# A change to a kernel

A Trainium2 kernel in raw Bass. Each change is traced through the code before it is run; then its result is given, and at the end why.

## The inputs

From the reference program:

~~~python
D_MODEL = 1024
BATCH = 1
SEQ = 256
DEPTH = 1
N_MIXERS = 3
N_HEADS = 16
HEAD_DIM = D_MODEL // N_HEADS
D_FF = 4 * D_MODEL
NORM_EPS = 1e-6
REL_BUCKETS = 32
REL_MAX_DIST = 128
MOBA_BLOCK = 256
MOBA_TOPK = 3
MOBA_Q_CHUNK = 16
A_IN_COLS = 3 * N_HEADS * HEAD_DIM
SWA_WINDOW = 128
SWA_BLOCK = 128
SWA_KV_HEADS = 2
SWA_GROUP = N_HEADS // SWA_KV_HEADS
B_IN_COLS = (N_HEADS + 2 * SWA_KV_HEADS) * HEAD_DIM
DSA_KV_RANK = D_MODEL // 4
DSA_IDX_HEADS = 8
DSA_IDX_DIM = 64
DSA_TOPK_MAX = 256
DSA_Q_CHUNK = 128
C_SPLITS = [N_HEADS * HEAD_DIM, DSA_KV_RANK, DSA_IDX_HEADS * DSA_IDX_DIM, DSA_IDX_DIM, DSA_IDX_HEADS]
C_IN_COLS = sum(C_SPLITS)
N_A = len(range(0, DEPTH, N_MIXERS))
N_B = len(range(1, DEPTH, N_MIXERS))
N_C = len(range(2, DEPTH, N_MIXERS))
kernel_name = "hybrid_moba_swa_dsa_trunk"
_drawn_inputs = setup_inputs
def setup_inputs(seed: int = 0) -> dict:
    key = jax.random.key(seed)
    ks = jax.random.split(key, 20)
    nrm = lambda k, shape, fan_in: jax.random.normal(k, shape, jnp.float32) * fan_in ** -0.5
    gain = lambda k, shape: 1.0 + 0.02 * jax.random.normal(k, shape, jnp.float32)
    D, HD = D_MODEL, N_HEADS * HEAD_DIM
    return {
        "x": jax.random.normal(ks[0], (BATCH, SEQ, D), jnp.float32),
        "rel_bias": 0.5 * jax.random.normal(ks[1], (REL_BUCKETS, N_HEADS), jnp.float32),
        "norm_mix": gain(ks[2], (DEPTH, D)),
        "norm_mlp": gain(ks[3], (DEPTH, D)),
        "mlp_up": nrm(ks[4], (DEPTH, D, D_FF), D),
        "mlp_down": nrm(ks[5], (DEPTH, D_FF, D), D_FF),
        "a_w_in": nrm(ks[6], (N_A, D, A_IN_COLS), D),
        "a_w_out": nrm(ks[7], (N_A, HD, D), HD),
        "b_w_in": nrm(ks[8], (N_B, D, B_IN_COLS), D),
        "b_sinks": 0.5 * jax.random.normal(ks[9], (N_B, N_HEADS), jnp.float32),
        "b_w_out": nrm(ks[10], (N_B, HD, D), HD),
        "c_w_in": nrm(ks[11], (N_C, D, C_IN_COLS), D),
        "c_kv_norm": gain(ks[12], (N_C, DSA_KV_RANK)),
        "c_w_uk": nrm(ks[13], (N_C, DSA_KV_RANK, N_HEADS, HEAD_DIM), DSA_KV_RANK),
        "c_w_uv": nrm(ks[14], (N_C, DSA_KV_RANK, N_HEADS, HEAD_DIM), DSA_KV_RANK),
        "c_w_out": nrm(ks[15], (N_C, HD, D), HD),
        "final_norm": gain(ks[16], (D,)),
    }
def setup_inputs(seed=0):
    import zlib
    import numpy as np
    out = dict(_drawn_inputs(seed))
    spreads = {}
    factors = {'norm_mix': 7.759, 'norm_mlp': 10.056, 'final_norm': 8.176}
    for name, (base, spread) in spreads.items():
        noise = np.random.default_rng([zlib.crc32(name.encode()), seed]).standard_normal(out[name].shape)
        drawn = base * np.exp(spread * noise) if base else spread * noise
        out[name] = __import__('jax').numpy.asarray(drawn.astype(out[name].dtype))
    for name, factor in factors.items():
        out[name] = (out[name] * factor).astype(out[name].dtype)
    return out
~~~

## The kernel

This version passes the check below. Parts that the changes do not touch are left out, as marked.

~~~python
from contextlib import ExitStack
import numpy as np
import concourse.bass as bass
from concourse import mybir
F32 = mybir.dt.float32
F32R = mybir.dt.float32r
ALU = mybir.AluOpType
ACT = mybir.ActivationFunctionType
P = 128
D = 1024
T = 256
TB = T // P
KB = D // P
HEADS = 16
DH = D // HEADS
PAIRS = HEADS // 2
F = 4 * D
CW = 256
CHUNKS_IN = D // CW
CHUNKS_OUT = D // CW
CHUNKS_UP = F // CW
CE = D * CW // P
HALF = CE // 2
SLOTS = 4
OUT0 = 3 * CHUNKS_IN
MLP0 = OUT0 + CHUNKS_OUT
WHOLE_MIX = 3
WHOLE = 1
SPLIT0 = 2 * (MLP0 - WHOLE)
PIECES = 4
FILL = 3
YT_FIRST = 5
ROOT = 1.0 / 32
assert ROOT * ROOT * D == 1.0
IN_PARTS = [(0, "v"), (0, "q"), (0, "k")] + [(c, part) for c in range(1, CHUNKS_IN) for part in "qkv"]
PART_BASE = {"q": 0, "k": D, "v": 2 * D}
BUCKETS = 32
MAX_DIST = 128
BV = P + T
EPS = 1e-6
MASKED = 3.0e38
SCALE = DH ** -0.5
HI, LO = 0, 1
# ... lines 44 to 49 left out
def build(nc, x, rel_bias, norm_mix, norm_mlp, mlp_up, mlp_down, w_in, w_out, final_norm,
# ... lines 51 to 57 left out
    bias_dram = nc.dram_tensor("bias_by_distance", [HEADS, BV], F32, kind="Internal").ap()
    with ExitStack() as ctx:
        def sb(name, shape, dt=F32):
            return ctx.enter_context(nc.sbuf_tensor(name, shape, dt))
        def sem(name):
            return ctx.enter_context(nc.semaphore(name))
        h_sb = sb("h_sb", [P, TB, D])
        y_sb = sb("y_sb", [P, TB, D])
        yT = sb("yT", [P, KB, 2, T], F32R)
        raw = sb("raw", [P, SLOTS, CE])
        w_hi = sb("w_hi", [P, SLOTS, CE], F32R)
        w_lo = sb("w_lo", [P, SLOTS, CE], F32R)
        qT = sb("qT", [P, 2, T])
        kT = sb("kT", [P, 2, T])
        v_sb = sb("v_sb", [P, 2, TB, CW])
        bias_sb = sb("bias_sb", [P, 4, T])
        probs = sb("probs", [P, 4, 3 * P])
        pT = sb("pT", [P, 4, 3 * P])
        oT = sb("oT", [P, PAIRS, 2, T], F32R)
        yF = sb("yF", [P, KB, T])
        warm = sb("warm", [P, 256])
        part = sb("part", [P, 2, T])
        z_sb = sb("z_sb", [P, 2, T])
        s_sb = sb("s_sb", [P, 2, T])
        hT = sb("hT", [P, 2, 2, 2, T], F32R)
        gain = sb("gain", [P, D])
# ... lines 84 to 86 left out
        ident = sb("ident", [P, P])
# ... lines 88 to 90 left out
        negmax = sb("negmax", [P, 4, TB])
        rowsum = sb("rowsum", [P, 4, TB])
        rinv = sb("rinv", [P, 4, TB])
        stat = sb("stat", [P, 6, 6])
        SS0, SS1, SS2, PART_VAR, SD, RSTD = range(6)
        MEAN, INV, INV_ROOT = SS2, RSTD, SD
        bank = [ctx.enter_context(nc.psum_tensor(f"bank{i}", [P, 512], F32)) for i in range(8)]
        UNIT = [0, 1]
        FIRST_UNIT = {"q": [0, 1], "k": [4, 5]}
        SCORE = [2, 3, 4, 5]
        VALUES = [6, 7]
        MIX = 2
        BIAS = 3
        IDLE = 7
        ACC = [[0, 1], [2, 3]]
        UP = [4, 5]
        NORM = [[4, 5], [6, 7]]
        SPREAD = [4, 5]
        FIRST = [[4, 4, 6, 6, 5, 5, 5, 5], [6, 6, 6, 6, 7, 7, 7, 7]]
# ... lines 110 to 114 left out
        gain_next, bias_loaded = sem("gain_next"), sem("bias_loaded")
# ... lines 116 to 121 left out
        hi_done, lo_done = sem("hi_done"), sem("lo_done")
# ... lines 123 to 126 left out
        unit_done, v_ready, part_done, qk_ready = sem("unit_done"), sem("v_ready"), sem("part_done"), sem("qk_ready")
        scores_done, biased, exp_done = sem("scores_done"), sem("biased"), sem("exp_done")
        rinv_done, normed = sem("rinv_done"), sem("normed")
        pt_done, pt_ready = sem("pt_done"), sem("pt_ready")
        pv_done, othi_done, ot_ready = sem("pv_done"), sem("othi_done"), sem("ot_ready")
# ... lines 132 to 140 left out
        def rows(slot_tensor, slot):
            return slot_tensor[:, slot, :].rearrange("p (k n) -> p k n", k=2)
        def yN(ks, tb):
            return y_sb[:, tb, :].rearrange("p (k n) -> p k n", k=KB)[:, ks, :]
        def unit_of(c, part):
            return 2 * IN_PARTS.index((c, part))
        def unit_bank(c, part, i):
            return bank[FIRST_UNIT[part][i] if c == 0 else UNIT[i]]
# ... lines 149 to 186 left out
        def _(pool):
# ... lines 188 to 194 left out
            for b in range(2):
                pool.wait_ge(yhi_done, b + 1)
                ks, tok = slice(4 * b, 4 * b + 4), slice(0, P)
                nc.gpsimd.tensor_tensor(yT[:, ks, LO, tok], yN(ks, 0), yT[:, ks, HI, tok].bitcast(F32),
                                        ALU.subtract).then_inc(ylo0_pool, 1)
            pool.wait_ge(bias_stored, 16)
            pool.wait_ge(raw_full[2], 16)
            def tiles(a):
                src = bass.AP(tensor=bias_dram.tensor, offset=bias_dram.offset + a * (4 * BV),
                              ap=[[1, P], [BV, 4], [1, T]])
                nc.gpsimd.dma_start(bias_sb[:], src).then_inc(bias_loaded, 16)
            tiles(0)
            for a in range(1, CHUNKS_IN):
                pool.wait_ge(biased, 4 * a)
                tiles(a)
                if a == 2:
                    nc.gpsimd.dma_start(gain[:], norm_mlp.partition_broadcast(P).rearrange("p a d -> p (a d)")
                                        ).then_inc(gain_next, 16)
            pool.wait_ge(y_done, 2 * TB)
            nc.gpsimd.dma_start(gain[:], final_norm.partition_broadcast(P)).then_inc(gain_next, 16)
        @block.tensor
        def _(pe):
# ... lines 217 to 266 left out
            def v_unit(c, tb):
                n = unit_of(c, "v")
                slot = n // 2 % SLOTS
                pe.wait_ge(lo_done, n + 2 - 2 * WHOLE)
                unit_free(n + tb)
                wh, wl = cols(w_hi, slot), cols(w_lo, slot)
                acc = bank[UNIT[tb]][:, 0:CW]
                tok = slice(tb * P, (tb + 1) * P)
                for k in range(KB):
                    mm(acc, yT[:, k, HI, tok], wh[:, k, :], start=(k == 0), stop=False)
                    mm(acc, yT[:, k, HI, tok], wl[:, k, :], start=False, stop=False)
                    last = mm(acc, yT[:, k, LO, tok], wh[:, k, :], start=False, stop=(k == KB - 1))
                last.then_inc(unit_done, 1)
            def qk_unit(c, part, i):
                n = unit_of(c, part)
                pe.wait_ge(lo_done, n + 2 - 2 * WHOLE)
                unit_free(n + i)
                wide(bank[UNIT[i]], n // 2 % SLOTS, i)
                narrow(bank[UNIT[i]], n // 2 % SLOTS, i).then_inc(unit_done, 1)
            def first_tile(part):
                n = unit_of(0, part)
                wh, wl = cols(w_hi, n // 2), cols(w_lo, n // 2)
                for i in range(2):
                    if part == "q":
                        unit_free(n + i)
                    for k in range(KB):
                        if i == 0 and k % 4 == 0:
                            pe.wait_ge(hi_done, n - 2 * WHOLE + k // 4 + 1)
                        if i == 0 and k % 4 == 0 and part == "q":
                            pe.wait_ge(ylo0_pool, k // 4 + 1)
                            pe.wait_ge(ylo_done, k // 4 + 1)
                        mm(unit_bank(0, part, i)[:], wh[:, k, i * P:(i + 1) * P], yT[:, k, :, :], start=(k == 0),
                           stop=False, skip_group_check=True)
                for i in range(2):
                    for k in range(KB):
                        if i == 0 and k % 4 == 0:
                            pe.wait_ge(lo_done, n - 2 * WHOLE + k // 4 + 1)
                        last = mm(unit_bank(0, part, i)[:, 0:T], wl[:, k, i * P:(i + 1) * P], yT[:, k, HI, :],
                                  start=False, stop=(k == KB - 1), skip_group_check=True)
                    last.then_inc(unit_done, 1)
            def wide(dst, slot, i):
                wh = cols(w_hi, slot)
                for k in range(KB):
                    mm(dst[:], wh[:, k, i * P:(i + 1) * P], yT[:, k, :, :], start=(k == 0), stop=False,
                       skip_group_check=True)
            def narrow(dst, slot, i):
                wl = cols(w_lo, slot)
                for k in range(KB):
# ... lines 315 to 317 left out
            def scores(a):
                for p in range(2):
                    pe.wait_ge(qk_ready, 4 * a + 3 + p)
                    heads = [(bank[SCORE[2 * p + h]], slice(h * DH, (h + 1) * DH)) for h in range(2)]
                    for dst, dims in heads:
                        mm(dst[:, 0:P], qT[dims, p, P:T], kT[dims, p, 0:P], start=True, stop=True)
                    for dst, dims in heads:
                        mm(dst[:, P:3 * P], qT[dims, p, 0:P], kT[dims, p, :], start=True, stop=True
                           ).then_inc(scores_done, 1)
            def probs_T(a, p):
                for h in range(2):
                    pe.wait_ge(normed, 4 * a + 2 * p + h + 1)
                    for b in range(3):
                        last = nc.tensor.transpose(bank[SCORE[2 * p + h]][:, (2 - b) * P:(3 - b) * P],
                                                   probs[:, 2 * p + h, b * P:(b + 1) * P], ident[:])
                    last.then_inc(pt_done, 1)
            def values(a):
                pe.wait_ge(v_ready, 2 * a + 2)
                if a:
                    pe.wait_ge(ot_ready, 2 * a)
                for p in range(2):
                    pe.wait_ge(pt_ready, 4 * a + 2 * p + 2)
                    heads = [(bank[VALUES[p]][h * DH:(h + 1) * DH, :], 2 * p + h,
                              slice((2 * p + h) * DH, (2 * p + h + 1) * DH)) for h in range(2)]
                    for dst, s, own in heads:
                        mm(dst[:, 0:T], v_sb[:, a % 2, 0, own], pT[:, s, P:3 * P], start=True, stop=False)
                    for dst, s, own in heads:
                        last = mm(dst[:, 0:P], v_sb[:, a % 2, 1, own], pT[:, s, 0:P], start=False, stop=True)
                    last.then_inc(pv_done, 1)
            def accumulate(lhs, slot, r, tb, start, stop, halves=(0, 1)):
                wh, wl = rows(w_hi, slot), rows(w_lo, slot)
                for l, w, first in ((HI, wh, start), (HI, wl, False), (LO, wh, False)):
# ... lines 350 to 352 left out
                return last
            def mix(tb, k):
                q = k // 2
                pe.wait_ge(lo_done, 2 * (OUT0 + q - WHOLE) + 2)
                pe.wait_ge(ot_ready, k + 1)
                last = accumulate(lambda l: oT[:, k, l, tb * P:(tb + 1) * P], q, k % 2, tb, k == 0, False)
                if tb == 1 and k % 2:
                    last.then_inc(wout_used, 1)
# ... lines 361 to 433 left out
            pe.wait_ge(tables_loaded, 32)
            mm(bank[BIAS][0:HEADS, 0:T], rel_sb[:], onehot_sb[:], start=True, stop=True).then_inc(bias_summed, 1)
            v_first(0)
            v_first(1)
            first_tile("q")
            first_tile("k")
            for c in range(1, CHUNKS_IN):
                a = c - 1
                qk_unit(c, "q", 0)
                if c == 1:
                    scores(0)
                qk_unit(c, "q", 1)
                qk_unit(c, "k", 0)
                if c == 1:
                    qk_unit(c, "k", 1)
                for p in range(2):
                    probs_T(a, p)
                if c > 1:
                    qk_unit(c, "k", 1)
                v_unit(c, 0)
                v_unit(c, 1)
                values(a)
                scores(c)
            a = CHUNKS_IN - 1
            pe.wait_ge(v_ready, TB * CHUNKS_IN)
            for k in range(5):
                mix(0, k)
            for p in range(2):
                probs_T(a, p)
            mix(0, 5)
            pe.wait_ge(pt_ready, 4 * a + 2)
            mix(1, 0)
            values(a)
            mix(1, 1)
            mix(1, 2)
# ... lines 469 to 495 left out
        def _(act):
# ... lines 497 to 502 left out
            def hi_tile(t, half):
                hi(t % SLOTS, half, 16 * (t // SLOTS + 1), (unit_done, 2 * (t - SLOTS) + 2) if t > SLOTS else None)
            def hi_mlp(f, par, down, half, used):
                hi(2 * par + down, half, 8 * (f - par) + 16 * (MLP0 // SLOTS + 1), used)
# ... lines 507 to 541 left out
            def v_scaled(tb):
                act.wait_ge(unit_done, tb + 1)
                act.wait_ge(rstd_done, tb + 1)
                nc.scalar.activation(v_sb[:, 0, tb, :], bank[UNIT[tb]][:, 0:CW], ACT.Copy,
                                     scale=stat[:, tb, RSTD:RSTD + 1]).then_inc(v_ready, 1)
            def v_copy(c, tb):
                act.wait_ge(unit_done, unit_of(c, "v") + tb + 1)
                nc.scalar.copy(v_sb[:, c % 2, tb, :], bank[UNIT[tb]][:, 0:CW]).then_inc(v_ready, 1)
            def qk_part(c, part_, i):
                act.wait_ge(unit_done, unit_of(c, part_) + i + 1)
                if (c, part_) in ((0, "k"), (1, "q")):
                    act.wait_ge(qk_ready, 2 * c + i + 1)
                nc.scalar.activation(part[:, i, :], unit_bank(c, part_, i)[:, T:2 * T], ACT.Copy,
                                     scale=-SCALE if part_ == "q" else 1.0).then_inc(part_done, 1)
            def softmax_exp(a, s):
                act.wait_ge(biased, 4 * a + s + 1)
                for tb, own in ((0, slice(0, P)), (1, slice(P, 3 * P))):
                    last = nc.scalar.activation(probs[:, s, own], probs[:, s, own], ACT.Exp,
                                                bias=negmax[:, s, tb:tb + 1], scale=-1.0,
                                                accum_out=rowsum[:, s, tb:tb + 1])
                last.then_inc(exp_done, 1)
            def out_hi(a, p):
                act.wait_ge(pv_done, 2 * a + p + 1)
                nc.scalar.copy(oT[:, 2 * a + p, HI, :], bank[VALUES[p]][:, T - 1::-1]).then_inc(othi_done, 1)
            def up_part(f, i):
                act.wait_ge(up_done, 2 * f + i + 1)
                nc.scalar.copy(part[:, i, :], bank[UP[i]][:, T:2 * T]).then_inc(upart_done, 1)
            def h_hi(f, par, i):
                act.wait_ge(s_done, 2 * f + i + 1)
                nc.scalar.copy(hT[:, par, i, HI, :], s_sb[:, i, :]).then_inc(hhi_done, 1)
            def step(f, par, first=False, last=False):
                if not first:
                    for half in range(2):
# ... lines 575 to 620 left out
            for c in range(1, CHUNKS_IN):
                a, t = c - 1, 3 * c + 3
                if c == 1:
                    qk_part(c, "q", 0)
                    hi_tile(t - 1, 1)
                softmax_exp(a, 0)
                softmax_exp(a, 1)
                if c == 1:
                    qk_part(c, "q", 1)
                softmax_exp(a, 2)
                if c > 1:
                    qk_part(c, "q", 0)
                softmax_exp(a, 3)
                if c > 1:
                    out_hi(a - 1, 0)
                    out_hi(a - 1, 1)
                hi_tile(t, 0)
                if c > 1:
                    qk_part(c, "q", 1)
                    hi_tile(t, 1)
                    hi_tile(t + 1, 0)
                qk_part(c, "k", 0)
                if c == 1:
                    hi_tile(t, 1)
                    hi_tile(t + 1, 0)
                hi_tile(t + 1, 1)
                qk_part(c, "k", 1)
                hi_tile(t + 2, 0)
                v_copy(c, 0)
                hi_tile(t + 2, 1)
                v_copy(c, 1)
            a = CHUNKS_IN - 1
            for head in range(4):
                softmax_exp(a, head)
            out_hi(a - 1, 0)
            out_hi(a - 1, 1)
            hi_tile(OUT0 + 3, 0)
            hi_tile(OUT0 + 3, 1)
            nc.scalar.preload_act_table(ACT.Sqrt)
            out_hi(a, 0)
            out_hi(a, 1)
# ... lines 662 to 699 left out
        def _(dve):
            v = nc.vector
            def f32(ap):
                return ap.bitcast(F32)
# ... lines 704 to 708 left out
            def lo_tile(t, half):
                lo(t % SLOTS, half, 2 * (t - WHOLE) + half)
# ... lines 711 to 784 left out
            def qk_sum(c, part_, i):
                dve.wait_ge(part_done, 4 * c + 2 * (part_ == "k") + i + 1)
                dst = qT[:, i, ::-1] if part_ == "q" else kT[:, i, :]
                v.scalar_tensor_tensor(dst, unit_bank(c, part_, i)[:, 0:T], -SCALE if part_ == "q" else 1.0, part[:, i, :],
                                       ALU.mult, ALU.add).then_inc(qk_ready, 1)
            def add_bias(a, s):
                if s == 0:
                    dve.wait_ge(bias_loaded, a * 16 + 16)
                dve.wait_ge(scores_done, 4 * a + s + 1)
                for tb, own, bias in ((0, slice(0, P), slice(P, T)), (1, slice(P, 3 * P), slice(0, T))):
                    last = v.tensor_tensor_reduce(probs[:, s, own], bank[SCORE[s]][:, own], bias_sb[:, s, bias],
                                                  1.0, MASKED, ALU.add, ALU.min,
                                                  negmax[:, s, tb:tb + 1])
                last.then_inc(biased, 1)
            def pT_copy(a, s):
                dve.wait_ge(pt_done, 4 * a + s + 1)
                v.tensor_copy(pT[:, s, :], bank[SCORE[s]][:, 0:3 * P]).then_inc(pt_ready, 1)
            def sum_inverse(a, s):
                dve.wait_ge(exp_done, 4 * a + s + 1)
                v.reciprocal(rinv[:, s, :], rowsum[:, s, :]).then_inc(rinv_done, 1)
            def normalise(a, s):
                dve.wait_ge(rinv_done, 4 * a + s + 1)
                for tb, own in ((0, slice(0, P)), (1, slice(P, 3 * P))):
                    last = v.tensor_scalar(probs[:, s, own], probs[:, s, own], rinv[:, s, tb:tb + 1], None, ALU.mult)
                last.then_inc(normed, 1)
            def softmax(a, unit=None):
                add_bias(a, 0)
                add_bias(a, 1)
                if unit is not None:
                    qk_sum(unit, "q", 0)
                sum_inverse(a, 0)
                add_bias(a, 2)
                normalise(a, 0)
                sum_inverse(a, 1)
                add_bias(a, 3)
                normalise(a, 1)
            def softmax_rest(a):
                sum_inverse(a, 2)
                sum_inverse(a, 3)
                normalise(a, 2)
                normalise(a, 3)
            def out_lo(a, p):
                dve.wait_ge(othi_done, 2 * a + p + 1)
                v.tensor_tensor(oT[:, 2 * a + p, LO, :], bank[VALUES[p]][:, T - 1::-1],
                                f32(oT[:, 2 * a + p, HI, :]), ALU.subtract).then_inc(ot_ready, 1)
            def residual(tb, c):
                dve.wait_ge(mix_done, 2 * tb + c + 1)
                own = slice(c * 512, (c + 1) * 512)
                v.tensor_tensor(h_sb[:, tb, own], bank[ACC[tb][c]][:], h_sb[:, tb, own], ALU.add).then_inc(h_done, 1)
            def up_sum(f, i):
                dve.wait_ge(upart_done, 2 * f + i + 1)
                v.tensor_tensor(z_sb[:, i, :], bank[UP[i]][:, 0:T], part[:, i, :], ALU.add).then_inc(z_done, 1)
                dve.wait_ge(z_done, 2 * f + i + 1)
                v.scalar_tensor_tensor(s_sb[:, i, :], z_sb[:, i, :], 0.0, z_sb[:, i, :], ALU.max, ALU.mult
# ... lines 839 to 886 left out
            for c in range(1, CHUNKS_IN):
                a, t = c - 1, 3 * c + 3
                if c == 1:
                    softmax(a, c)
                    qk_sum(c, "q", 1)
                    softmax_rest(a)
                    lo_tile(t - 1, 1)
                    qk_sum(c, "k", 0)
                    lo_tile(t, 0)
                    qk_sum(c, "k", 1)
                    for s in range(4):
                        pT_copy(a, s)
                    lo_tile(t, 1)
                    lo_tile(t + 1, 0)
                else:
                    softmax(a)
                    qk_sum(c, "q", 0)
                    softmax_rest(a)
                    out_lo(a - 1, 0)
                    out_lo(a - 1, 1)
                    lo_tile(t, 0)
                    qk_sum(c, "q", 1)
                    lo_tile(t, 1)
                    qk_sum(c, "k", 0)
                    lo_tile(t + 1, 0)
                    for s in range(4):
                        pT_copy(a, s)
                    qk_sum(c, "k", 1)
                lo_tile(t + 1, 1)
                lo_tile(t + 2, 0)
                lo_tile(t + 2, 1)
            a = CHUNKS_IN - 1
            softmax(a)
            softmax_rest(a)
            out_lo(a - 1, 0)
            out_lo(a - 1, 1)
            lo_tile(OUT0 + 3, 0)
            for s in range(4):
                pT_copy(a, s)
            lo_tile(OUT0 + 3, 1)
            out_lo(a, 0)
            out_lo(a, 1)
# ... lines 929 to 968 left out
_INS = ["x", "rel_bias", "norm_mix", "norm_mlp", "mlp_up", "mlp_down", "a_w_in", "a_w_out", "final_norm"]
def kernel(**inputs):
# ... lines 971 to 974 left out
    for name, a in [(n, np.ascontiguousarray(inputs[n])) for n in _INS] + list(shape_constants().items()):
        arrays[f"in_{name}_dram"] = a
        args.append(nc.dram_tensor(f"in_{name}_dram", a.shape, mybir.dt.from_np(a.dtype), kind="ExternalInput").ap())
    out = nc.dram_tensor("out_0_dram", (1, T, D), F32, kind="ExternalOutput").ap()
# ... lines 979 to 982 left out
~~~

## The check

Each version is built for the chip and then run in the instruction-level simulator with its race detector on. The run must end, and the outputs must be finite and agree with the reference within bounds. A version can fail by a data race, a semaphore race, a deadlock, NaN or inf, wrong values, a read of memory that it has not written, or a refusal by the build. The simulator fills memory that was never written with NaN and refuses most reads of bytes that still belong to an earlier tile. The race detector takes semaphore waits and drains, with what follows from them, as order. Queue order serves between TensorE's matmuls and transposes, except in the row-tile case below; on another engine it does not order a compute instruction's write after an earlier compute instruction's read, whatever the distance. It also counts as data races, when nothing orders them, two engines on one PSUM bank and 32-partition quadrant, reads included; two matmuls from different row tiles of one tiling mode into one bank and quadrant; and two Pool instructions in which different Q7 cores both read or both write the same 16 partitions, the cores being counted from each operand's start partition. A wait on an engine's compute instruction covers its earlier compute instructions. Most reads of SBUF or PSUM bytes last written under another tensor's name are refused, padding included.

## Change 1, to the kernel above

~~~diff
--- before.py
+++ after.py
@@ -32,7 +32,11 @@
 YT_FIRST = 5
 ROOT = 1.0 / 32
 assert ROOT * ROOT * D == 1.0
-IN_PARTS = [(0, "v"), (0, "q"), (0, "k")] + [(c, part) for c in range(1, CHUNKS_IN) for part in "qkv"]
+IN_PARTS = [(0, "v"), (0, "q"), (0, "k"), (1, "q"), (1, "k"), (1, "v"),
+            (2, "q"), (2, "k"), (3, "q"), (3, "k"), (2, "v"), (3, "v")]
+GROUPS = CHUNKS_IN // 2
+GP = PAIRS // GROUPS
+GH = 2 * GP
 PART_BASE = {"q": 0, "k": D, "v": 2 * D}
 BUCKETS = 32
 MAX_DIST = 128
@@ -67,19 +71,16 @@
         raw = sb("raw", [P, SLOTS, CE])
         w_hi = sb("w_hi", [P, SLOTS, CE], F32R)
         w_lo = sb("w_lo", [P, SLOTS, CE], F32R)
-        qT = sb("qT", [P, 2, T])
-        kT = sb("kT", [P, 2, T])
-        v_sb = sb("v_sb", [P, 2, TB, CW])
-        bias_sb = sb("bias_sb", [P, 4, T])
-        probs = sb("probs", [P, 4, 3 * P])
-        pT = sb("pT", [P, 4, 3 * P])
+        qT = sb("qT", [P, 2, 2, T])
+        kT = sb("kT", [P, 2, 2, T])
+        v_sb = sb("v_sb", [P, TB, 2, CW])
+        bias_sb = sb("bias_sb", [P, GH, T])
+        probs_all = sb("probs", [P, GH * 3 * P])
+        probs = probs_all[:].rearrange("p (s n) -> p s n", s=GH)
+        yF = probs_all[:, 0:KB * T].rearrange("p (k t) -> p k t", k=KB)
         oT = sb("oT", [P, PAIRS, 2, T], F32R)
-        yF = sb("yF", [P, KB, T])
         warm = sb("warm", [P, 256])
         part = sb("part", [P, 2, T])
-        z_sb = sb("z_sb", [P, 2, T])
-        s_sb = sb("s_sb", [P, 2, T])
-        hT = sb("hT", [P, 2, 2, 2, T], F32R)
         gain = sb("gain", [P, D])
         squares = sb("squares", [P, 2, 512])
         mix_rows = sb("mix_rows", [KB, P])
@@ -88,17 +89,24 @@
         onehot_sb = sb("onehot_sb", [BUCKETS, T])
         bv_sb = sb("bv_sb", [HEADS, BV])
         rel_sb = sb("rel_sb", [BUCKETS, HEADS])
-        negmax = sb("negmax", [P, 4, TB])
-        rowsum = sb("rowsum", [P, 4, TB])
-        rinv = sb("rinv", [P, 4, TB])
+        negmax = sb("negmax", [P, GH, TB])
+        rowsum = sb("rowsum", [P, GH, TB])
+        rinv = sb("rinv", [P, GH, TB])
         stat = sb("stat", [P, 6, 6])
+        with nc.sbuf_tensor("pT", [P, GH * 3 * P], F32) as pt_all:
+            pt_main = pt_all[:, 0:4 * 512].rearrange("p (m n) -> p m n", m=4)
+            pt_ex = pt_all[:, 4 * 512:6 * 512].rearrange("p (m n) -> p m n", m=2)
+        hT = sb("hT", [P, 2, 2, 2, T], F32R)
+        z_sb = sb("z_sb", [P, 2, T])
+        s_sb = sb("s_sb", [P, 2, T])
         SS0, SS1, SS2, PART_VAR, SD, RSTD = range(6)
         MEAN, INV, INV_ROOT = SS2, RSTD, SD
         bank = [ctx.enter_context(nc.psum_tensor(f"bank{i}", [P, 512], F32)) for i in range(8)]
         UNIT = [0, 1]
         FIRST_UNIT = {"q": [0, 1], "k": [4, 5]}
-        SCORE = [2, 3, 4, 5]
-        VALUES = [6, 7]
+        MAIN = [2, 3, 4, 5]
+        EXTRA = [6, 7]
+        VALUES = [[0, 1], [6, 7]]
         MIX = 2
         BIAS = 3
         IDLE = 7
@@ -127,7 +135,7 @@
         unit_done, v_ready, part_done, qk_ready = sem("unit_done"), sem("v_ready"), sem("part_done"), sem("qk_ready")
         scores_done, biased, exp_done = sem("scores_done"), sem("biased"), sem("exp_done")
         rinv_done, normed = sem("rinv_done"), sem("normed")
-        pt_done, pt_ready = sem("pt_done"), sem("pt_ready")
+        pt_done, pt_ready, px_ready = sem("pt_done"), sem("pt_ready"), sem("px_ready")
         pv_done, othi_done, ot_ready = sem("pv_done"), sem("othi_done"), sem("ot_ready")
         mix_done, wout_used, h_done = sem("mix_done"), sem("wout_used"), sem("h_done")
         up_done, upart_done, z_done = sem("up_done"), sem("upart_done"), sem("z_done")
@@ -202,14 +210,15 @@
             def tiles(a):
                 src = bass.AP(tensor=bias_dram.tensor, offset=bias_dram.offset + a * (4 * BV),
                               ap=[[1, P], [BV, 4], [1, T]])
-                nc.gpsimd.dma_start(bias_sb[:], src).then_inc(bias_loaded, 16)
+                nc.gpsimd.dma_start(bias_sb[:, a % 2 * 4:a % 2 * 4 + 4, :], src).then_inc(bias_loaded, 16)
             tiles(0)
-            for a in range(1, CHUNKS_IN):
-                pool.wait_ge(biased, 4 * a)
-                tiles(a)
-                if a == 2:
-                    nc.gpsimd.dma_start(gain[:], norm_mlp.partition_broadcast(P).rearrange("p a d -> p (a d)")
-                                        ).then_inc(gain_next, 16)
+            tiles(1)
+            pool.wait_ge(biased, 4)
+            tiles(2)
+            nc.gpsimd.dma_start(gain[:], norm_mlp.partition_broadcast(P).rearrange("p a d -> p (a d)")
+                                ).then_inc(gain_next, 16)
+            pool.wait_ge(biased, GH)
+            tiles(3)
             pool.wait_ge(y_done, 2 * TB)
             nc.gpsimd.dma_start(gain[:], final_norm.partition_broadcast(P)).then_inc(gain_next, 16)
         @block.tensor
@@ -315,35 +324,62 @@
                     last = mm(dst[:, 0:T], wl[:, k, i * P:(i + 1) * P], yT[:, k, HI, :], start=False,
                               stop=(k == KB - 1), skip_group_check=True)
                 return last
-            def scores(a):
-                for p in range(2):
-                    pe.wait_ge(qk_ready, 4 * a + 3 + p)
-                    heads = [(bank[SCORE[2 * p + h]], slice(h * DH, (h + 1) * DH)) for h in range(2)]
-                    for dst, dims in heads:
-                        mm(dst[:, 0:P], qT[dims, p, P:T], kT[dims, p, 0:P], start=True, stop=True)
-                    for dst, dims in heads:
-                        mm(dst[:, P:3 * P], qT[dims, p, 0:P], kT[dims, p, :], start=True, stop=True
+            def v_wide(tb):
+                n = unit_of(2, "v")
+                slot = n // 2 % SLOTS
+                pe.wait_ge(lo_done, n + 4 - 2 * WHOLE)
+                pe.wait_ge(ot_ready, 2 * tb + 2)
+                def both(slots, k):
+                    return slots[:, slot:slot + 2, :].rearrange("p s (k n) -> p s k n", k=KB)[:, :, k, :]
+                acc = bank[UNIT[tb]][:].rearrange("p (s n) -> p s n", s=2)
+                tok = slice(tb * P, (tb + 1) * P)
+                for k in range(KB):
+                    mm(acc, yT[:, k, HI, tok], both(w_hi, k), start=(k == 0), stop=False)
+                    mm(acc, yT[:, k, HI, tok], both(w_lo, k), start=False, stop=False)
+                    last = mm(acc, yT[:, k, LO, tok], both(w_hi, k), start=False, stop=(k == KB - 1))
+                last.then_inc(unit_done, 1 + 2 * tb)
+            def scores(g):
+                for p in range(GP):
+                    c, i = 2 * g + p // 2, p % 2
+                    pe.wait_ge(qk_ready, 4 * c + 3 + i)
+                    if g == 0 and p == 0:
+                        pe.wait_ge(qk_ready, 4)
+                    heads = [(bank[EXTRA[h]][:, p * P:(p + 1) * P],
+                              bank[MAIN[h + 2 * (p // 2)]][:, p % 2 * T:p % 2 * T + T],
+                              slice(h * DH, (h + 1) * DH)) for h in range(2)]
+                    for extra, main, dims in heads:
+                        mm(extra, qT[dims, c % 2, i, P:T], kT[dims, c % 2, i, 0:P], start=True, stop=True)
+                    for extra, main, dims in heads:
+                        mm(main, qT[dims, c % 2, i, 0:P], kT[dims, c % 2, i, :], start=True, stop=True
                            ).then_inc(scores_done, 1)
-            def probs_T(a, p):
-                for h in range(2):
-                    pe.wait_ge(normed, 4 * a + 2 * p + h + 1)
-                    for b in range(3):
-                        last = nc.tensor.transpose(bank[SCORE[2 * p + h]][:, (2 - b) * P:(3 - b) * P],
-                                                   probs[:, 2 * p + h, b * P:(b + 1) * P], ident[:])
-                    last.then_inc(pt_done, 1)
-            def values(a):
-                pe.wait_ge(v_ready, 2 * a + 2)
-                if a:
-                    pe.wait_ge(ot_ready, 2 * a)
-                for p in range(2):
-                    pe.wait_ge(pt_ready, 4 * a + 2 * p + 2)
-                    heads = [(bank[VALUES[p]][h * DH:(h + 1) * DH, :], 2 * p + h,
-                              slice((2 * p + h) * DH, (2 * p + h + 1) * DH)) for h in range(2)]
-                    for dst, s, own in heads:
-                        mm(dst[:, 0:T], v_sb[:, a % 2, 0, own], pT[:, s, P:3 * P], start=True, stop=False)
-                    for dst, s, own in heads:
-                        last = mm(dst[:, 0:P], v_sb[:, a % 2, 1, own], pT[:, s, 0:P], start=False, stop=True)
-                    last.then_inc(pv_done, 1)
+            def probs_T(g, j):
+                pe.wait_ge(normed, GH * g + j + 1)
+                if j == 0:
+                    pe.wait_ge(biased, GH * (g + 1))
+                main = bank[MAIN[j // 2]][:, j % 2 * T:j % 2 * T + T]
+                extra = bank[EXTRA[j // 4]][:, j % 4 * P:(j % 4 + 1) * P]
+                for b, dst in ((0, main[:, P:T]), (1, main[:, 0:P]), (2, extra)):
+                    last = nc.tensor.transpose(dst, probs[:, j, b * P:(b + 1) * P], ident[:])
+                last.then_inc(pt_done, 1)
+            def values(g):
+                pe.wait_ge(v_ready, 4 + 2 * g)
+                for p in range(GP):
+                    if g == 0 and p % 2 == 0:
+                        pe.wait_ge(qk_ready, 4 * CHUNKS_IN - 1 + p // 2)
+                    pe.wait_ge(pt_ready, GP * g + p + 1)
+                    if p % 2 == 0:
+                        pe.wait_ge(px_ready, 2 * g + p // 2 + 1)
+                    out = bank[VALUES[g][p // 2]][:, p % 2 * T:p % 2 * T + T]
+                    heads = [(out[h * DH:(h + 1) * DH, :], pt_main[:, p, h * T:(h + 1) * T],
+                              pt_ex[:, p // 2, (p % 2 * 2 + h) * P:(p % 2 * 2 + h + 1) * P],
+                              slice((p % 2 * 2 + h) * DH, (p % 2 * 2 + h + 1) * DH)) for h in range(2)]
+                    for dst, main, extra, own in heads:
+                        mm(dst, v_sb[:, 0, p // 2, own], main, start=True, stop=False, skip_group_check=True)
+                    for dst, main, extra, own in heads:
+                        last = mm(dst[:, 0:P], v_sb[:, 1, p // 2, own], extra, start=False, stop=True,
+                                  skip_group_check=True)
+                    if p % 2:
+                        last.then_inc(pv_done, 1)
             def accumulate(lhs, slot, r, tb, start, stop, halves=(0, 1)):
                 wh, wl = rows(w_hi, slot), rows(w_lo, slot)
                 for l, w, first in ((HI, wh, start), (HI, wl, False), (LO, wh, False)):
@@ -437,35 +473,41 @@
             v_first(1)
             first_tile("q")
             first_tile("k")
-            for c in range(1, CHUNKS_IN):
-                a = c - 1
-                qk_unit(c, "q", 0)
-                if c == 1:
-                    scores(0)
-                qk_unit(c, "q", 1)
-                qk_unit(c, "k", 0)
-                if c == 1:
-                    qk_unit(c, "k", 1)
-                for p in range(2):
-                    probs_T(a, p)
-                if c > 1:
-                    qk_unit(c, "k", 1)
-                v_unit(c, 0)
-                v_unit(c, 1)
-                values(a)
-                scores(c)
-            a = CHUNKS_IN - 1
-            pe.wait_ge(v_ready, TB * CHUNKS_IN)
-            for k in range(5):
-                mix(0, k)
-            for p in range(2):
-                probs_T(a, p)
+            for part in "qk":
+                for i in range(2):
+                    qk_unit(1, part, i)
+            for tb in range(TB):
+                v_unit(1, tb)
+            scores(0)
+            for part in "qk":
+                for i in range(2):
+                    qk_unit(2, part, i)
+            for j in range(4):
+                probs_T(0, j)
+            for i in range(2):
+                qk_unit(3, "q", i)
+            for j in range(4, GH):
+                probs_T(0, j)
+            for i in range(2):
+                qk_unit(3, "k", i)
+            values(0)
+            scores(1)
+            for tb in range(TB):
+                v_wide(tb)
+            for j in range(4):
+                probs_T(1, j)
+            pe.wait_ge(v_ready, 6)
+            mix(0, 0)
+            mix(0, 1)
+            for j in range(4, GH):
+                probs_T(1, j)
+            mix(0, 2)
+            mix(0, 3)
+            values(1)
+            for k in range(WHOLE_MIX):
+                mix(1, k)
+            mix(0, 4)
             mix(0, 5)
-            pe.wait_ge(pt_ready, 4 * a + 2)
-            mix(1, 0)
-            values(a)
-            mix(1, 1)
-            mix(1, 2)
             mix_last()
             mix_columns(0)
             transposes(0, 0)
@@ -542,27 +584,35 @@
             def v_scaled(tb):
                 act.wait_ge(unit_done, tb + 1)
                 act.wait_ge(rstd_done, tb + 1)
-                nc.scalar.activation(v_sb[:, 0, tb, :], bank[UNIT[tb]][:, 0:CW], ACT.Copy,
+                nc.scalar.activation(v_sb[:, tb, 0, :], bank[UNIT[tb]][:, 0:CW], ACT.Copy,
                                      scale=stat[:, tb, RSTD:RSTD + 1]).then_inc(v_ready, 1)
-            def v_copy(c, tb):
-                act.wait_ge(unit_done, unit_of(c, "v") + tb + 1)
-                nc.scalar.copy(v_sb[:, c % 2, tb, :], bank[UNIT[tb]][:, 0:CW]).then_inc(v_ready, 1)
+            def v_copy(tb):
+                act.wait_ge(unit_done, unit_of(1, "v") + tb + 1)
+                nc.scalar.copy(v_sb[:, tb, 1, :], bank[UNIT[tb]][:, 0:CW]).then_inc(v_ready, 1)
+            def v_copy_wide(tb):
+                act.wait_ge(unit_done, unit_of(2, "v") + 1 + 3 * tb)
+                nc.scalar.copy(v_sb[:, tb, :, :], bank[UNIT[tb]][:].rearrange("p (s n) -> p s n", s=2)
+                               ).then_inc(v_ready, 1)
             def qk_part(c, part_, i):
                 act.wait_ge(unit_done, unit_of(c, part_) + i + 1)
                 if (c, part_) in ((0, "k"), (1, "q")):
                     act.wait_ge(qk_ready, 2 * c + i + 1)
                 nc.scalar.activation(part[:, i, :], unit_bank(c, part_, i)[:, T:2 * T], ACT.Copy,
                                      scale=-SCALE if part_ == "q" else 1.0).then_inc(part_done, 1)
-            def softmax_exp(a, s):
-                act.wait_ge(biased, 4 * a + s + 1)
+            def softmax_exp(g, j):
+                act.wait_ge(biased, GH * g + j + 1)
                 for tb, own in ((0, slice(0, P)), (1, slice(P, 3 * P))):
-                    last = nc.scalar.activation(probs[:, s, own], probs[:, s, own], ACT.Exp,
-                                                bias=negmax[:, s, tb:tb + 1], scale=-1.0,
-                                                accum_out=rowsum[:, s, tb:tb + 1])
+                    last = nc.scalar.activation(probs[:, j, own], probs[:, j, own], ACT.Exp,
+                                                bias=negmax[:, j, tb:tb + 1], scale=-1.0,
+                                                accum_out=rowsum[:, j, tb:tb + 1])
                 last.then_inc(exp_done, 1)
-            def out_hi(a, p):
-                act.wait_ge(pv_done, 2 * a + p + 1)
-                nc.scalar.copy(oT[:, 2 * a + p, HI, :], bank[VALUES[p]][:, T - 1::-1]).then_inc(othi_done, 1)
+            def pt_extra(g, e):
+                act.wait_ge(pt_done, GH * g + 4 * e + 4)
+                nc.scalar.copy(pt_ex[:, e, :], bank[EXTRA[e]][:]).then_inc(px_ready, 1)
+            def out_hi(g, b):
+                act.wait_ge(pv_done, 2 * g + b + 1)
+                turned = bank[VALUES[g][b]][:].rearrange("p (a t) -> p a t", a=2)[:, :, ::-1]
+                nc.scalar.copy(oT[:, 4 * g + 2 * b:4 * g + 2 * b + 2, HI, :], turned).then_inc(othi_done, 1)
             def up_part(f, i):
                 act.wait_ge(up_done, 2 * f + i + 1)
                 nc.scalar.copy(part[:, i, :], bank[UP[i]][:, T:2 * T]).then_inc(upart_done, 1)
@@ -618,47 +668,63 @@
             hi_tile(4, 1)
             qk_part(0, "k", 1)
             hi_tile(5, 0)
-            for c in range(1, CHUNKS_IN):
-                a, t = c - 1, 3 * c + 3
-                if c == 1:
-                    qk_part(c, "q", 0)
-                    hi_tile(t - 1, 1)
-                softmax_exp(a, 0)
-                softmax_exp(a, 1)
-                if c == 1:
-                    qk_part(c, "q", 1)
-                softmax_exp(a, 2)
-                if c > 1:
-                    qk_part(c, "q", 0)
-                softmax_exp(a, 3)
-                if c > 1:
-                    out_hi(a - 1, 0)
-                    out_hi(a - 1, 1)
-                hi_tile(t, 0)
-                if c > 1:
-                    qk_part(c, "q", 1)
-                    hi_tile(t, 1)
-                    hi_tile(t + 1, 0)
-                qk_part(c, "k", 0)
-                if c == 1:
-                    hi_tile(t, 1)
-                    hi_tile(t + 1, 0)
-                hi_tile(t + 1, 1)
-                qk_part(c, "k", 1)
-                hi_tile(t + 2, 0)
-                v_copy(c, 0)
-                hi_tile(t + 2, 1)
-                v_copy(c, 1)
-            a = CHUNKS_IN - 1
-            for head in range(4):
-                softmax_exp(a, head)
-            out_hi(a - 1, 0)
-            out_hi(a - 1, 1)
-            hi_tile(OUT0 + 3, 0)
-            hi_tile(OUT0 + 3, 1)
+            qk_part(1, "q", 0)
+            hi_tile(5, 1)
+            qk_part(1, "q", 1)
+            hi_tile(6, 0)
+            hi_tile(6, 1)
+            qk_part(1, "k", 0)
+            hi_tile(7, 0)
+            qk_part(1, "k", 1)
+            hi_tile(7, 1)
+            v_copy(0)
+            hi_tile(8, 0)
+            hi_tile(8, 1)
+            v_copy(1)
+            hi_tile(9, 0)
+            for j in range(3):
+                softmax_exp(0, j)
+            qk_part(2, "q", 0)
+            softmax_exp(0, 3)
+            softmax_exp(0, 4)
+            qk_part(2, "q", 1)
+            softmax_exp(0, 5)
+            softmax_exp(0, 6)
+            qk_part(2, "k", 0)
+            softmax_exp(0, 7)
+            hi_tile(9, 1)
+            qk_part(2, "k", 1)
+            hi_tile(10, 0)
+            pt_extra(0, 0)
+            qk_part(3, "q", 0)
+            hi_tile(10, 1)
+            hi_tile(11, 0)
+            qk_part(3, "q", 1)
+            hi_tile(11, 1)
+            pt_extra(0, 1)
+            hi_tile(12, 0)
+            qk_part(3, "k", 0)
+            hi_tile(12, 1)
+            qk_part(3, "k", 1)
+            out_hi(0, 0)
+            out_hi(0, 1)
+            hi_tile(13, 0)
+            hi_tile(13, 1)
+            for j in range(6):
+                softmax_exp(1, j)
+            v_copy_wide(0)
+            for j in range(6, GH):
+                softmax_exp(1, j)
             nc.scalar.preload_act_table(ACT.Sqrt)
-            out_hi(a, 0)
-            out_hi(a, 1)
+            v_copy_wide(1)
+            pt_extra(1, 0)
+            hi_tile(14, 0)
+            hi_tile(14, 1)
+            pt_extra(1, 1)
+            hi_tile(15, 0)
+            out_hi(1, 0)
+            out_hi(1, 1)
+            hi_tile(15, 1)
             for half in range(2):
                 hi_mlp(0, 0, 0, half, (wout_used, 1))
             norm_square(1, 0, 0, (h_done, 1), ss_early)
@@ -784,49 +850,47 @@
                                 ).then_inc(ylo_done, 1)
             def qk_sum(c, part_, i):
                 dve.wait_ge(part_done, 4 * c + 2 * (part_ == "k") + i + 1)
-                dst = qT[:, i, ::-1] if part_ == "q" else kT[:, i, :]
+                dst = qT[:, c % 2, i, ::-1] if part_ == "q" else kT[:, c % 2, i, :]
                 v.scalar_tensor_tensor(dst, unit_bank(c, part_, i)[:, 0:T], -SCALE if part_ == "q" else 1.0, part[:, i, :],
                                        ALU.mult, ALU.add).then_inc(qk_ready, 1)
-            def add_bias(a, s):
-                if s == 0:
-                    dve.wait_ge(bias_loaded, a * 16 + 16)
-                dve.wait_ge(scores_done, 4 * a + s + 1)
-                for tb, own, bias in ((0, slice(0, P), slice(P, T)), (1, slice(P, 3 * P), slice(0, T))):
-                    last = v.tensor_tensor_reduce(probs[:, s, own], bank[SCORE[s]][:, own], bias_sb[:, s, bias],
+            def add_bias(g, j):
+                p, h = j // 2, j % 2
+                if j == 0:
+                    dve.wait_ge(scores_done, GH * (g + 1))
+                if j % 4 == 0:
+                    dve.wait_ge(bias_loaded, 16 * (2 * g + j // 4 + 1))
+                extra = bank[EXTRA[h]][:, p * P:(p + 1) * P]
+                main = bank[MAIN[h + 2 * (p // 2)]][:, p % 2 * T:p % 2 * T + T]
+                for tb, own, src, bias in ((0, slice(0, P), extra, slice(P, T)), (1, slice(P, 3 * P), main, slice(0, T))):
+                    last = v.tensor_tensor_reduce(probs[:, j, own], src, bias_sb[:, j, bias],
                                                   1.0, MASKED, ALU.add, ALU.min,
-                                                  negmax[:, s, tb:tb + 1])
+                                                  negmax[:, j, tb:tb + 1])
                 last.then_inc(biased, 1)
-            def pT_copy(a, s):
-                dve.wait_ge(pt_done, 4 * a + s + 1)
-                v.tensor_copy(pT[:, s, :], bank[SCORE[s]][:, 0:3 * P]).then_inc(pt_ready, 1)
-            def sum_inverse(a, s):
-                dve.wait_ge(exp_done, 4 * a + s + 1)
-                v.reciprocal(rinv[:, s, :], rowsum[:, s, :]).then_inc(rinv_done, 1)
-            def normalise(a, s):
-                dve.wait_ge(rinv_done, 4 * a + s + 1)
+            def pt_copy(g, m):
+                dve.wait_ge(pt_done, GH * g + 2 * m + 2)
+                v.tensor_copy(pt_main[:, m, :], bank[MAIN[m]][:]).then_inc(pt_ready, 1)
+            def sum_inverse(g, j):
+                dve.wait_ge(exp_done, GH * g + j + 1)
+                v.reciprocal(rinv[:, j, :], rowsum[:, j, :]).then_inc(rinv_done, 1)
+            def normalise(g, j):
+                dve.wait_ge(rinv_done, GH * g + j + 1)
                 for tb, own in ((0, slice(0, P)), (1, slice(P, 3 * P))):
-                    last = v.tensor_scalar(probs[:, s, own], probs[:, s, own], rinv[:, s, tb:tb + 1], None, ALU.mult)
+                    last = v.tensor_scalar(probs[:, j, own], probs[:, j, own], rinv[:, j, tb:tb + 1], None, ALU.mult)
                 last.then_inc(normed, 1)
-            def softmax(a, unit=None):
-                add_bias(a, 0)
-                add_bias(a, 1)
-                if unit is not None:
-                    qk_sum(unit, "q", 0)
-                sum_inverse(a, 0)
-                add_bias(a, 2)
-                normalise(a, 0)
-                sum_inverse(a, 1)
-                add_bias(a, 3)
-                normalise(a, 1)
-            def softmax_rest(a):
-                sum_inverse(a, 2)
-                sum_inverse(a, 3)
-                normalise(a, 2)
-                normalise(a, 3)
-            def out_lo(a, p):
-                dve.wait_ge(othi_done, 2 * a + p + 1)
-                v.tensor_tensor(oT[:, 2 * a + p, LO, :], bank[VALUES[p]][:, T - 1::-1],
-                                f32(oT[:, 2 * a + p, HI, :]), ALU.subtract).then_inc(ot_ready, 1)
+            def softmax_step(g, j):
+                sum_inverse(g, j - 2)
+                add_bias(g, j)
+                normalise(g, j - 2)
+            def softmax_end(g):
+                for j in (GH - 2, GH - 1):
+                    sum_inverse(g, j)
+                for j in (GH - 2, GH - 1):
+                    normalise(g, j)
+            def out_lo(g, b):
+                dve.wait_ge(othi_done, 2 * g + b + 1)
+                own = slice(4 * g + 2 * b, 4 * g + 2 * b + 2)
+                turned = bank[VALUES[g][b]][:].rearrange("p (a t) -> p a t", a=2)[:, :, ::-1]
+                v.tensor_tensor(oT[:, own, LO, :], turned, f32(oT[:, own, HI, :]), ALU.subtract).then_inc(ot_ready, 2)
             def residual(tb, c):
                 dve.wait_ge(mix_done, 2 * tb + c + 1)
                 own = slice(c * 512, (c + 1) * 512)
@@ -884,48 +948,65 @@
             lo_tile(4, 1)
             qk_sum(0, "k", 1)
             lo_tile(5, 0)
-            for c in range(1, CHUNKS_IN):
-                a, t = c - 1, 3 * c + 3
-                if c == 1:
-                    softmax(a, c)
-                    qk_sum(c, "q", 1)
-                    softmax_rest(a)
-                    lo_tile(t - 1, 1)
-                    qk_sum(c, "k", 0)
-                    lo_tile(t, 0)
-                    qk_sum(c, "k", 1)
-                    for s in range(4):
-                        pT_copy(a, s)
-                    lo_tile(t, 1)
-                    lo_tile(t + 1, 0)
-                else:
-                    softmax(a)
-                    qk_sum(c, "q", 0)
-                    softmax_rest(a)
-                    out_lo(a - 1, 0)
-                    out_lo(a - 1, 1)
-                    lo_tile(t, 0)
-                    qk_sum(c, "q", 1)
-                    lo_tile(t, 1)
-                    qk_sum(c, "k", 0)
-                    lo_tile(t + 1, 0)
-                    for s in range(4):
-                        pT_copy(a, s)
-                    qk_sum(c, "k", 1)
-                lo_tile(t + 1, 1)
-                lo_tile(t + 2, 0)
-                lo_tile(t + 2, 1)
-            a = CHUNKS_IN - 1
-            softmax(a)
-            softmax_rest(a)
-            out_lo(a - 1, 0)
-            out_lo(a - 1, 1)
-            lo_tile(OUT0 + 3, 0)
-            for s in range(4):
-                pT_copy(a, s)
-            lo_tile(OUT0 + 3, 1)
-            out_lo(a, 0)
-            out_lo(a, 1)
+            qk_sum(1, "q", 0)
+            lo_tile(5, 1)
+            qk_sum(1, "q", 1)
+            lo_tile(6, 0)
+            lo_tile(6, 1)
+            qk_sum(1, "k", 0)
+            lo_tile(7, 0)
+            qk_sum(1, "k", 1)
+            lo_tile(7, 1)
+            lo_tile(8, 0)
+            lo_tile(8, 1)
+            lo_tile(9, 0)
+            add_bias(0, 0)
+            add_bias(0, 1)
+            softmax_step(0, 2)
+            softmax_step(0, 3)
+            qk_sum(2, "q", 0)
+            softmax_step(0, 4)
+            softmax_step(0, 5)
+            qk_sum(2, "q", 1)
+            softmax_step(0, 6)
+            qk_sum(2, "k", 0)
+            softmax_step(0, 7)
+            softmax_end(0)
+            lo_tile(9, 1)
+            qk_sum(2, "k", 1)
+            pt_copy(0, 0)
+            pt_copy(0, 1)
+            lo_tile(10, 0)
+            qk_sum(3, "q", 0)
+            lo_tile(10, 1)
+            lo_tile(11, 0)
+            qk_sum(3, "q", 1)
+            lo_tile(11, 1)
+            pt_copy(0, 2)
+            pt_copy(0, 3)
+            lo_tile(12, 0)
+            qk_sum(3, "k", 0)
+            lo_tile(12, 1)
+            qk_sum(3, "k", 1)
+            out_lo(0, 0)
+            out_lo(0, 1)
+            lo_tile(13, 0)
+            add_bias(1, 0)
+            add_bias(1, 1)
+            for j in range(2, GH):
+                softmax_step(1, j)
+            softmax_end(1)
+            lo_tile(13, 1)
+            pt_copy(1, 0)
+            pt_copy(1, 1)
+            lo_tile(14, 0)
+            lo_tile(14, 1)
+            pt_copy(1, 2)
+            pt_copy(1, 3)
+            lo_tile(15, 0)
+            out_lo(1, 0)
+            out_lo(1, 1)
+            lo_tile(15, 1)
             for half in range(2):
                 lo_mlp(0, 0, 0, half)
             for c in range(2):
~~~

### Trace

1. The hunks in order.
 - `IN_PARTS` reordered, with GROUPS=2, GP=4, GH=8.
 - Buffers: qT, kT, v_sb, bias_sb and probs regrouped; yF becomes a view of probs; pT is released at once, with hT, z_sb and s_sb allocated after it.
 - Banks: MAIN 2–5, EXTRA 6–7, VALUES [[0,1],[6,7]]. New semaphore `px_ready`.
 - Pool: `tiles` goes into halves of bias_sb, with new waits.
 - PE: `v_wide`, `scores`, `probs_T`, `values`, and a new order.
 - ACT: `v_copy_wide`, `pt_extra`, `out_hi`, and a new order.
 - DVE: `add_bias`, `pt_copy`, `out_lo`, `softmax_step`, and a new order.

2. Space. Per partition, probs 12288 + pT 12288 replaces probs 6144 + pT 6144 + yF 8192 + hT 8192 + z 2048 + s 2048 = 32768, a saving of 8192. qT and kT add 2048 each and bias_sb 4096, so 8192 comes back; the statistics add 96 bytes. hT + z + s = 12288, exactly pT's size. Growth is negligible.

3. Can hT, z or s collide with pT? The last pT reads are the matmuls of `values(1)`. `h_hi` and `up_sum` follow `up_done` chains from later PE work, and a wait on PE covers its earlier instructions. Each new name is written before it is read (`z_sb` by `up_sum`, `hT` HI by `h_hi`). The writers and readers of yF are partly left out; on the printed lines its bytes now carry the probs name, so no foreign-name read arises.

4. Do the unit counts agree? (2,"v") has index 10, so `unit_of` is 20. The ten earlier parts give `unit_done` 20; `v_wide(0)` makes 21 and `v_wide(1)`, adding 3, makes 24. `v_copy_wide` waits on 20+1+3*tb = 21 and 24. `hi_tile(14)` waits 22 and `hi_tile(15)` waits 24, both met only after the second wide unit, the last reader of slots 2 and 3. `lo_done` for `v_wide` is 20+4-2 = 22, tile 11 complete. These agree. `unit_free` is left out, so its behaviour under the new order is unseen.

5. Score banks. Head h writes EXTRA[h] and MAIN[h+2*(p//2)]: row tile 0 uses banks 6, 2, 4 and row tile 64 uses 7, 3, 5, so no bank takes both row tiles. Bank 4 held (0,"k",0) and bank 5 (0,"k",1); `pe.wait_ge(qk_ready, 4)` covers both. Each group is a single matmul, and start flags clear bits only, never data. DVE waits for `scores_done` 8(g+1) before its first read, after every score matmul of the group.

6. Transposes and layout. `probs_T` j=0 waits `biased` 8(g+1), so no score read remains. For j=5, the main part goes to bank MAIN[2] columns 256:512 and the extra to EXTRA[1] columns 128:256. `pt_copy` m=2 waits for 6 and `pt_extra` e=1 for 8, each after that bank's last transpose. Blocks b1, b0 fill main and b2 fills extra, matching v block 0 over the whole width and v block 1 onto columns 0:128. The values come out as before.

7. Value banks. For g=0, banks 0 and 1 last held (3,"k"); `qk_ready` 15 and 16 release them. For g=1, banks 6 and 7 are released by `px_ready` 3 and 4. For p=1, start=True clears the whole bank's bits on the quadrants written, as the Trainium skill's PSUM page states, but p=0's accumulation has already been issued in full, and PSUM writes land in issue order. `v_wide` waits `ot_ready` 2 and 4 before reusing banks 0 and 1, `mix(0,·)` follows `v_ready` 6, and `mix(1,·)` in banks 2 and 3 follows `pt_ready` 8.

8. Is there a cycle in the softmax? DVE step 2 needs exp 0; ACT runs exp 0–2, then `qk_part(2,"q",0)`. DVE reaches `qk_sum(2,"q",0)` after step 3, which needs exp 1. ACT exp 4 needs `add_bias(0,4)`, after that sum, whose part is already produced. Exp 6 needs `add_bias(0,6)`, after `qk_sum(2,"q",1)`, whose part precedes exp 5. Exp 7 follows `qk_part(2,"k",0)` in the same way. In group 1, exp 0–5 precede `v_copy_wide(0)`, and `v_wide` needs only `ot_ready`, signalled before `add_bias(1,0)`. No cycle appears on the printed lines.

9. The bias loads. The old Pool loop had `pool.wait_ge(biased, 4 * a)` before `tiles(a)`. Reaching biased 4a required `add_bias(a-1, 0)`, which waited `bias_loaded` 16a, so only one load was ever outstanding on that semaphore. The new text is:
 `tiles(0)`
 `tiles(1)`
 with nothing between. Both carry `.then_inc(bias_loaded, 16)`.

10. Can the wait for tile 0 be met by tile 1? `add_bias(0,0)` waits `bias_loaded` 16*(0+0+1) = 16. With both DMAs in flight the total can be, for example, 10 from tile 0 and 6 from tile 1, which satisfies 16 while six engines of tile 0 have not landed. The Trainium skill's DMA page gives this hazard: two DMAs in flight sharing one semaphore let the wait for the earlier one pass early, and each in-flight slot needs its own. It also says that one engine or queue does not order completions, so the shared Pool queue does not close it.

11. Does another wait separate them? Pool's preceding waits, `bias_stored` 16 and `raw_full[2]` 16, come before both loads. DVE reads `bias_sb[:, 0, ...]` after `scores_done` 8 and `bias_loaded` 16 only; `scores_done` says nothing of either DMA. No other printed wait sits between the two increments and the wait at 16, so the suspicion stands.

12. The second pair. `tiles(2)` starts after biased 4 and `tiles(3)` after biased 8, which implies `bias_loaded` 32, not 48. So `add_bias(1,0)`, waiting 48, can also be met by a mixture from tiles 2 and 3. The overwrites themselves are ordered: biased 4 covers reads of half 0 and biased 8 those of half 1.

13. The remaining new operands. The `out_hi` source is [P,2,256] reversed from one bank, and `out_lo` has one PSUM input and one SBUF input. `v_wide` moves 512 columns into one bank. The increments of 2 and 3 are unusual, since the Trainium skill's overview lists compute semaphores by 1; whether the builder objects is not shown.

14. Weighing. Banks, counts and layout close on the printed lines. The open fault is a wait at 16 that increments of two concurrent DMAs can both meet, repeated at 48. It would be reported as a semaphore race ahead of any data effect, since the late-landing bytes are reached only through that wait. The main uncertainty is whether the detector treats same-queue DMA increments as ordered.

Verdict before the run: it fails with a semaphore race (chance of passing: 24 in 100).

### Result

The version failed with a semaphore race.

~~~text
SemaphoreRace: DVE (I-1869) waits for semaphore $113 bias_loaded >= 16, which can be met by Pool (I-158) (incremented it to 16) and also by Pool (I-159) (incremented it to 32): on hardware the wait may pass after either.
~~~

## Trying a fix

Step 10 found it: DVE I-1869 is `add_bias(0, 0)` at 16, Pool I-158 `tiles(0)`, I-159 `tiles(1)`. Besides step 12's pair, `biased` 4 precedes the wait at 32, so tiles 1 and 2 mix too. Each load must follow the previous one's completion; one wait inside `tiles` serves all.

~~~diff
--- before.py
+++ after.py
@@ -211,4 +211,6 @@
                 src = bass.AP(tensor=bias_dram.tensor, offset=bias_dram.offset + a * (4 * BV),
                               ap=[[1, P], [BV, 4], [1, T]])
+                if a:
+                    pool.wait_ge(bias_loaded, 16 * a)
                 nc.gpsimd.dma_start(bias_sb[:, a % 2 * 4:a % 2 * 4 + 4, :], src).then_inc(bias_loaded, 16)
             tiles(0)
~~~

Before load a, Pool now waits for 16*a, so its increments are ordered after all that DVE's waits at 16, 32 and 48 count. The increments come from loads already issued, so no cycle arises, and the `biased` waits still guard both halves. No count or space total changes. The remaining risk is a second fault hidden behind this one, above all in left-out users of `yF` or in `unit_free`; the printed counts and banks close. Chance of passing: 79 in 100.

The patched version passed the check.

The run confirms that waiting in `tiles` for earlier loads removes the race; the patched version was not run on a chip. Each load's increments now follow those that earlier DVE waits count. That cures the fault but adds more order than needed: loads into different halves can no longer overlap, and Pool waits between them. A semaphore per half, in `tiles` and `add_bias`, would keep that overlap. So the try is too strict where it says that each load must follow the previous one's completion.

## Why change 1 failed

The deciding rule is that a wait for a count of DMA increments is safe only if each increment it did not count is ordered after the wait or after the increments it did count. The message reports a wait that breaks it. Before the change, the `biased` wait ahead of every later load gave that order.

A chip is exposed too: the DMA page of step 10 reports, observed on trn2, that completions of a later DMA can fill the count while part of the earlier buffer is stale. The kernel itself was not run on a chip.

The trace in hindsight. The forecast was right. Steps 9 and 10 decided it, and step 11 found no other wait between the two loads. The message confirms that pair and settles step 14's doubt about same-queue DMA increments. Step 12's second pair holds on recount, though it is not in the message; the patched version lacks it, since each load is issued only after the earlier ones have completed. Steps 12 and 14 missed the wait for 32 in `add_bias(0, 4)`, which `tiles(1)` and `tiles(2)` could both feed; the patched version orders those two as well. Step 12's claim that the overwrites are ordered holds against the reads only: the waits at 16 and 32 could pass with tile 0 or tile 1 still landing, so `tiles(2)` and `tiles(3)` were not ordered after every write of the load that filled their half before; the patched version orders them. Its pass settles step 13's doubt about increments of 2 and 3 for the check only. Steps 3 and 4 left `unit_free` and the users of `yF` open, as left-out lines. Step 8 is wrong that `v_wide` needs only `ot_ready`: it also waits for `lo_done` 22, but `lo_tile(11, 1)` precedes `add_bias(1, 0)` on DVE, so its finding of no cycle is unaffected.

To carry over. When a change issues a DMA earlier so that two loads are in flight, check whether they increment one semaphore and whether a wait for the first count can be met by the second load; give each in-flight buffer its own semaphore, let each load wait for the one before it, or issue the later load only after the wait for the earlier count has passed, as the old `biased` wait did.
